# A change to a kernel

A Trainium2 kernel in raw Bass. Each change is traced through the code before it is run; then its result is given, and at the end why.

## The inputs

From the reference program:

~~~python
D_MODEL = 1024
BATCH = 1
SEQ = 256
DEPTH = 2
PLE_DIM = 256
EPS = 1e-6
N_ATTN_HEADS = 8
N_BUCKETS = 32
MAX_DISTANCE = 128
SC_WIDTH = D_MODEL // 2
CONV_WIDTH = 3
SWA_HEADS = N_ATTN_HEADS
SWA_KV_HEADS = 2
SWA_HEAD_DIM = (D_MODEL // 2) // SWA_HEADS
SWA_WINDOW = 128
SWA_BLOCK = 128
SWA_Q_WIDTH = SWA_HEADS * SWA_HEAD_DIM
SWA_KV_WIDTH = SWA_KV_HEADS * SWA_HEAD_DIM
D_IN_EVEN = 3 * SC_WIDTH + SWA_Q_WIDTH + 2 * SWA_KV_WIDTH
MOBA_HEADS = N_ATTN_HEADS
MOBA_HEAD_DIM = D_MODEL // MOBA_HEADS
MOBA_BLOCK = 256
MOBA_TOPK = 3
MOBA_Q_CHUNK = 32
D_FF = ((8 * D_MODEL // 3 + 127) // 128) * 128
N_EXPERTS = 8
TOP_K = 2
D_FF_EXPERT = 7 * D_MODEL // 2
N_EVEN = (DEPTH + 1) // 2
N_ODD = DEPTH // 2
kernel_name = "hybrid_conv_swa_moba_moe_trunk"
_drawn_inputs = setup_inputs
def setup_inputs(seed: int = 0) -> dict:
    key = jax.random.key(seed)
    ks = iter(jax.random.split(key, 40))
    f32 = jnp.float32
    def dense(shape, fan_in):
        return jax.random.normal(next(ks), shape, f32) * (fan_in ** -0.5)
    def gain(shape):
        return 1.0 + 0.05 * jax.random.normal(next(ks), shape, f32)
    return {
        "x": jax.random.normal(next(ks), (BATCH, SEQ, D_MODEL), f32),
        "p": jax.random.normal(next(ks), (DEPTH, BATCH, SEQ, PLE_DIM), f32),
        "rel_bias": 0.5 * jax.random.normal(next(ks), (N_BUCKETS, N_ATTN_HEADS), f32),
        "final_norm": gain((D_MODEL,)),
        "e_norm_mix": gain((N_EVEN, D_MODEL)),
        "e_w_in": dense((N_EVEN, D_MODEL, D_IN_EVEN), D_MODEL),
        "e_conv_w": dense((N_EVEN, CONV_WIDTH, SC_WIDTH), CONV_WIDTH),
        "e_sinks": 0.5 * jax.random.normal(next(ks), (N_EVEN, SWA_HEADS), f32),
        "e_w_out": dense((N_EVEN, SC_WIDTH + SWA_Q_WIDTH, D_MODEL), SC_WIDTH + SWA_Q_WIDTH),
        "e_norm_ffn": gain((N_EVEN, D_MODEL)),
        "e_ffn_gate": dense((N_EVEN, D_MODEL, D_FF), D_MODEL),
        "e_ffn_up": dense((N_EVEN, D_MODEL, D_FF), D_MODEL),
        "e_ffn_down": dense((N_EVEN, D_FF, D_MODEL), D_FF),
        "e_norm_ple": gain((N_EVEN, D_MODEL)),
        "e_ple_gate": dense((N_EVEN, D_MODEL, D_MODEL), D_MODEL),
        "e_ple_proj": dense((N_EVEN, PLE_DIM, D_MODEL), PLE_DIM),
        "o_norm_mix": gain((N_ODD, D_MODEL)),
        "o_w_qkv": dense((N_ODD, D_MODEL, 3 * D_MODEL), D_MODEL),
        "o_w_o": dense((N_ODD, D_MODEL, D_MODEL), D_MODEL),
        "o_norm_ffn": gain((N_ODD, D_MODEL)),
        "o_router": dense((N_ODD, D_MODEL, N_EXPERTS), D_MODEL),
        "o_exp_gate": dense((N_ODD, N_EXPERTS, D_MODEL, D_FF_EXPERT), D_MODEL),
        "o_exp_up": dense((N_ODD, N_EXPERTS, D_MODEL, D_FF_EXPERT), D_MODEL),
        "o_exp_down": dense((N_ODD, N_EXPERTS, D_FF_EXPERT, D_MODEL), D_FF_EXPERT),
        "o_norm_ple": gain((N_ODD, D_MODEL)),
        "o_ple_gate": dense((N_ODD, D_MODEL, D_MODEL), D_MODEL),
        "o_ple_proj": dense((N_ODD, PLE_DIM, D_MODEL), PLE_DIM),
    }
def setup_inputs(seed=0):
    import zlib
    import numpy as np
    out = dict(_drawn_inputs(seed))
    spreads = {}
    factors = {'e_sinks': 4.742, 'o_norm_ple': 66.872, 'e_norm_ple': 3.262, 'o_norm_mix': 2.96}
    for name, (base, spread) in spreads.items():
        noise = np.random.default_rng([zlib.crc32(name.encode()), seed]).standard_normal(out[name].shape)
        drawn = base * np.exp(spread * noise) if base else spread * noise
        out[name] = jnp.asarray(drawn.astype(out[name].dtype))
    for name, factor in factors.items():
        out[name] = (out[name] * factor).astype(out[name].dtype)
    return out
~~~

## The kernel

This version passes the check below. Parts that the changes do not touch are left out, as marked.

~~~python
from contextlib import ExitStack
import numpy as np
import concourse.bass as bass
from concourse import mybir
# ... lines 5 to 10 stand in the diff
P = 128
SEQ, D, HEADS, BUCKETS, PLE = 256, 1024, 8, 32, 256
TT = SEQ // P
KC = D // P
EPS = 1e-6
HALF = 512
MASKED = -1e30
DIAGS = 3 * P
SC = D // 2
SWA_D, SWA_KV, SWA_WINDOW = 64, 2, 128
MOBA_D = D // HEADS
D_FF = 2816
PAIRS = D_FF // (2 * P)
EXPERTS, TOP_K, D_FFE = 8, 2, 3584
BLOCKS = D_FFE // HALF
EXTRA = 3
JOBS = EXPERTS + EXTRA
# ... lines 28 to 37 left out
JOB_TILES = 6 * BLOCKS
# ... lines 39 to 42 left out
C_EIDX = C_BEFORE + EXPERTS * EXPERTS
C_END = C_EIDX + EXPERTS
# ... lines 45 to 64 left out
def trunk(nc, x, p, rel_bias, final_norm, e_norm_mix, e_w_in, e_conv_w, e_sinks, e_w_out,
          e_norm_ffn, e_ffn_gate, e_ffn_up, e_ffn_down, e_norm_ple, e_ple_gate, e_ple_proj,
          o_norm_mix, o_w_qkv, o_w_o, o_norm_ffn, o_router, o_exp_gate, o_exp_up, o_exp_down,
          o_norm_ple, o_ple_gate, o_ple_proj, consts, onehots, out):
# ... lines 69 to 74 stand in the diff
        def sem(name):
            return ctx.enter_context(nc.semaphore(name))
        raw = sb("raw", [P, RAW, TILE])
        w_hi = sb("w_hi", [P, SPLIT, TILE], F32R)
        w_lo = sb("w_lo", [P, SPLIT, TILE], F32R)
        h = sb("h", [P, TT, D])
        xn = sb("xn", [P, TT, D])
        x_hi = sb("x_hi", [P, KC, SEQ], F32R)
        x_lo = sb("x_lo", [P, KC, SEQ], F32R)
        m_hi = sb("m_hi", [P, KC, SEQ], F32R)
        m_lo = sb("m_lo", [P, KC, SEQ], F32R)
# ... lines 86 to 90 left out
        zeros_r = sb("zeros_r", [P, P], F32R)
# ... lines 92 to 103 left out
        work = sb("work", [P, 6 * D])
# ... lines 105 to 107 left out
        p_raw = work[:, 5 * D:6 * D].rearrange("p (l t n) -> p l t n", l=2, t=TT)
        q0T = work[:, 0:D].rearrange("p (j t) -> p j t", j=4)
        k0T = work[:, D:D + SEQ]
        v0 = work[:, D + SEQ:D + 2 * SEQ].rearrange("p (t n) -> p t n", t=TT)
        c_sb = work[:, 1536:2048].rearrange("p (j t) -> p j t", j=2)
        cu = work[:, 2048:2048 + 4 * (SEQ + 2)].rearrange("p (j t) -> p j t", j=4)
        conv_y = work[:, 3200:3712].rearrange("p (j t) -> p j t", j=2)
        conv_a = work[:, 3712:4224].rearrange("p (j t) -> p j t", j=2)
        q1T = work[:, 0:2 * D].rearrange("p (j t) -> p j t", j=HEADS)
        k1T = work[:, 2 * D:4 * D].rearrange("p (j t) -> p j t", j=HEADS)
        v1 = work[:, 4 * D:6 * D].rearrange("p (t n) -> p t n", t=TT)
# ... lines 119 to 124 stand in the diff
        place = work[:, 3 * D + 4 * P:3 * D + 6 * P]
        route = work[:, 4 * D:5 * D]
        logitT = work[0:EXPERTS, 5 * D:5 * D + SEQ]
        hid_hi = [m_hi[:, 2 * i:2 * i + 2] for i in range(2)]
        hid_lo = [m_lo[:, 2 * i:2 * i + 2] for i in range(2)]
        hidT_hi = m_hi[:, 0:2].rearrange("p a (b s) -> p (a b) s", b=2)
        hidT_lo = m_lo[:, 0:2].rearrange("p a (b s) -> p (a b) s", b=2)
# ... lines 132 to 137 stand in the diff
        bank = [ctx.enter_context(nc.psum_tensor(f"bank{i}", [P, HALF], F32)) for i in range(8)]
        tile_loaded = [sem(f"tile_loaded{i}") for i in range(RAW)]
        hi_made, lo_made, tile_used = sem("hi_made"), sem("lo_made"), sem("tile_used")
        x_loaded, cst_loaded = [sem("x_loaded0"), sem("x_loaded1")], sem("cst_loaded")
        diag_in_loaded, aux_loaded = sem("diag_in_loaded"), sem("aux_loaded")
        first_gain_loaded = sem("first_gain_loaded")
        gain_loaded = [sem("gain_loaded0"), sem("gain_loaded1")]
        diag_ready, diag_copied = sem("diag_ready"), sem("diag_copied")
        diag_stored = [sem("diag_stored0"), sem("diag_stored1")]
        bias_loaded = [sem("bias_loaded0"), sem("bias_loaded1")]
        taps_ready, taps_made = sem("taps_ready"), sem("taps_made")
        pT_ready, p_hi_made, p_lo_made = sem("pT_ready"), sem("p_hi_made"), sem("p_lo_made")
        r_hi_made, r_lo_made = sem("r_hi_made"), sem("r_lo_made")
        memsets_done = sem("memsets_done")
        h_ready, squares_made, xn_ready = sem("h_ready"), sem("squares_made"), sem("xn_ready")
        xT_ready, x_hi_made, x_lo_made = sem("xT_ready"), sem("x_hi_made"), sem("x_lo_made")
        vec_step = sem("vec_step")
        q0_made, kv0_made, c_made, b_made = sem("q0_made"), sem("kv0_made"), sem("c_made"), sem("b_made")
        conv_hi_made, conv_lo_made, conv_made = sem("conv_hi_made"), sem("conv_lo_made"), sem("conv_made")
        qkv1_made = sem("qkv1_made")
        scores_ready, negmax_ready, exp_made = sem("scores_ready"), sem("negmax_ready"), sem("exp_made")
        probs_ready, probT_ready, probT_made = sem("probs_ready"), sem("probT_ready"), sem("probT_made")
        oT_ready, oT_hi_made, oT_lo_made = sem("oT_ready"), sem("oT_hi_made"), sem("oT_lo_made")
        silu_made, hid_made = sem("silu_made"), sem("hid_made")
        hid_hi_made, hid_lo_made = sem("hid_hi_made"), sem("hid_lo_made")
        gated_made = sem("gated_made")
        sig_made, proj_made = sem("sig_made"), sem("proj_made")
        logitT_ready, logitT_made = sem("logitT_ready"), sem("logitT_made")
        logits_ready, route_exp_ready, route_exp_made = sem("logits_ready"), sem("route_exp_ready"), sem("route_exp_made")
        chosen_ready, ranks_ready, jobs_ready = sem("chosen_ready"), sem("ranks_ready"), sem("jobs_ready")
        pick_made, gather_ready, xg_hi_made, xg_lo_made = sem("pick_made"), sem("gather_ready"), sem("xg_hi_made"), sem("xg_lo_made")
        job_read = sem("job_read")
        pickT_ready, place_made = sem("pickT_ready"), sem("place_made")
# ... lines 171 to 177 stand in the diff
        def last_job(eng):
            eng.wait_ge(jobs_ready, 1)
            return eng.value_load(job_int[0:1, 3:4], min_val=EXPERTS - 1, max_val=JOBS - 1)
        def each_job(eng, body):
            with eng.Fori(0, EXPERTS - 1) as j:
                body(j)
            last = last_job(eng)
            with eng.If(last > EXPERTS - 1):
                with eng.Fori(EXPERTS - 1, last) as j:
                    body(j)
            body(last, last=True)
            return last + 1
# ... lines 190 to 210 left out
        def _(sp):
# ... lines 212 to 270 left out
            nj = last_job(sp) + 1
# ... lines 272 to 276 left out
            for q in range(4):
                t, cols = q // 2, slice(q % 2 * HALF, (q % 2 + 1) * HALF)
                sp.wait_ge(xn_ready, 4 * 6 + q + 1)
                sp.dma_start(out[0, t * P:(t + 1) * P, cols], xn[:, t, cols]).then_inc(out_stored, 16)
            sp.wait_ge(out_stored, 16 * 4)
        @block.gpsimd
        def _(pool):
# ... lines 284 to 289 left out
            pool.dma_start(sink[:, :], bass.AP(tensor=e_sinks.tensor, offset=0, ap=[[0, P], [1, HEADS]])).then_inc(aux_loaded, 16)
# ... lines 291 to 295 left out
            def store_diagonals(layer):
                pool.dma_start(diag_dram[layer], diag[:, layer * DIAGS:(layer + 1) * DIAGS].unsqueeze(1)
                               .broadcast_to((HEADS, P, DIAGS))).then_inc(diag_stored[layer], 16)
            def load_bias(layer):
                pool.wait_ge(diag_stored[layer], 16)
                for first, col, n in ((P, 0, P), (0, P, 2 * P)):
                    pool.dma_start(bias[:, :, col:col + n],
                                   bass.AP(tensor=diag_dram.tensor, offset=layer * HEADS * P * DIAGS + P - 1 + first,
                                           ap=[[DIAGS - 1, P], [P * DIAGS, HEADS], [1, n]])).then_inc(bias_loaded[layer], 16)
            pool.wait_ge(diag_copied, 2)
            store_diagonals(0)
            load_bias(0)
# ... lines 308 to 316 stand in the diff
               .then_inc(first_gain_loaded, 16)
            act.dma_start(cst[:, :], consts).then_inc(cst_loaded, 16)
            def split(n, slot=None, rounds=None):
                slot = n % RAW if slot is None else slot
                rounds = n // RAW if rounds is None else rounds
                act.wait_ge(tile_loaded[slot], 16 * rounds + 16)
                act.activation(w_hi[:, slot % SPLIT], raw[:, slot], ACT.Copy).then_inc(hi_made, 1)
# ... lines 324 to 328 left out
            def norm(i, between):
                for t in range(TT):
                    for half in range(2):
                        act.wait_ge(*((h_ready, 4 * (i - 1) + 2 * t + half + 1) if i else (x_loaded[t], 16)))
                        at = slice(half * HALF, (half + 1) * HALF)
# ... lines 334 to 338 left out
                for g, half, t, b in norm_groups(i):
                    act.wait_ge(xT_ready, 4 * i + g + 1)
                    act.activation(x_hi[:, 4 * half:4 * half + 4, t * P:(t + 1) * P],
                                   b[:, :].rearrange("p (c t) -> p c t", c=4), ACT.Copy).then_inc(x_hi_made, 1)
            def attention(layer, lead, extra):
# ... lines 344 to 353 left out
                def output(hd):
                    act.wait_ge(oT_ready, first + hd + 1)
                    dst, src = head_out(layer, hd, m_hi)
                    act.activation(dst, src, ACT.Copy).then_inc(oT_hi_made, 1)
# ... lines 358 to 360 left out
                for hd in range(HEADS):
# ... lines 362 to 367 left out
                    act.activation(probT[:, hd % 2], bank[6][:, 0:DIAGS], ACT.Copy).then_inc(probT_made, 1)
# ... lines 369 to 371 left out
            def split_q(n):
                act.wait_ge(tile_loaded[n], 16)
                for dst, src in zip(by_group(w_hi[:, n], True), by_group(raw[:, n], False)):
                    ins = act.activation(dst, src, ACT.Copy)
                ins.then_inc(hi_made, 1)
# ... lines 377 to 379 left out
            for l in range(2):
                act.wait_ge(diag_ready, l + 1)
                act.activation(diag[:, l * DIAGS:(l + 1) * DIAGS], bank[2 + l][0:HEADS, 0:DIAGS], ACT.Copy).then_inc(diag_copied, 1)
            step(Q0_T)
            act.wait_ge(tile_used, Q0_T + 2)
            for j in range(4):
                act.activation(q0T[:, j], bank[j][:, 0:SEQ], ACT.Copy).then_inc(q0_made, 1)
            split(Q0_T + 1 + SPLIT)
            act.wait_ge(tile_used, KV_T + 1)
            act.activation(k0T, bank[4][:, 0:SEQ], ACT.Copy).then_inc(kv0_made, 1)
            act.activation(v0, bank[5][:, 0:SEQ].rearrange("p (t n) -> p t n", t=TT), ACT.Copy).then_inc(kv0_made, 1)
            split(KV_T + SPLIT)
            act.wait_ge(taps_ready, 1)
            act.activation(conv_w[:, :], bank[1][:, 0:12], ACT.Copy).then_inc(taps_made, 1)
            for l in range(2):
                act.wait_ge(pT_ready, l + 1)
                act.activation(p_hi[:, l], bank[6 + l][:, :].rearrange("p (c t) -> p c t", c=2), ACT.Copy).then_inc(p_hi_made, 1)
            act.activation(r_hi[:, :, :], r_raw[:, :, :], ACT.Copy).then_inc(r_hi_made, 1)
# ... lines 398 to 402 left out
            def conv_tile(n):
                act.wait_ge(tile_used, CONV_T + n + 1)
                i, part = n // 3, n % 3
                if part == 0:
                    if i:
                        act.wait_ge(conv_made, 1)
                    act.activation(c_sb, bank[(3 * i) % 4][:, :].rearrange("p (j t) -> p j t", j=2), ACT.Copy).then_inc(c_made, 1)
                if part == 2:
                    act.wait_ge(conv_made, i + 1)
                    act.activation(m_hi[:, 2 * i:2 * i + 2], conv_a, ACT.Copy).then_inc(conv_hi_made, 1)
# ... lines 413 to 418 left out
            def ffn_up(n, i, parity, slot, rounds):
# ... lines 420 to 424 left out
                act.activation(hid_hi[parity], hid.rearrange("p (j t) -> p j t", j=2), ACT.Copy).then_inc(hid_hi_made, 1)
# ... lines 426 to 429 left out
            with act.Fori(0, (PAIRS - 1) // 2) as r:
# ... lines 431 to 433 left out
                    step(n + 2 + 6 * r, (n + 2) % RAW, rounds(n + 2) + r)
            def sigmoids(done, n):
                for b in range(4):
# ... lines 437 to 442 stand in the diff
            sigmoids(2, PLE0_T + 4)
            norm(3, lambda: step(PLE0_T + 3))
            load_table(2, ACT.Exp)
# ... lines 446 to 451 stand in the diff
                else:
                    dst, src = v1[:, :, pair * 2 * P:(pair + 1) * 2 * P], bank[i % 4][:, :].rearrange("p (t n) -> p t n", t=TT)
                act.activation(dst, src, ACT.Copy).then_inc(qkv1_made, 1)
# ... lines 455 to 466 left out
            act.activation(logitT, bank[0][0:EXPERTS, 0:SEQ], ACT.Copy).then_inc(logitT_made, 1)
# ... lines 468 to 473 left out
            for b in range(4):
                act.activation(proj1[:, b], bank[b][:, :], ACT.Copy).then_inc(proj_made, 1)
            def gathered(j):
                for half in range(2):
                    act.wait_ge(gather_ready, 2 * j + (half + 1))
                    act.activation(x_hi[:, 4 * half:4 * half + 4, 0:P],
                                   bank[4 + half][:, :].rearrange("p (c t) -> p c t", c=4), ACT.Copy).then_inc(xg_hi_made, 1)
            def expert(j, last=False):
# ... lines 482 to 489 left out
                def silu_of():
                    act.activation(silu, bank[0][:, :], ACT.Silu).then_inc(e_silu_made, 1)
                def hidT_of(b):
                    act.wait_ge(hidT_ready, BLOCKS * j + b + 1)
                    act.activation(hidT_hi, bank[2][:, :].rearrange("p (c t) -> p c t", c=4), ACT.Copy).then_inc(hidT_hi_made, 1)
                st(0)
# ... lines 496 to 520 stand in the diff
            load_table(4, ACT.Sigmoid)
            n = GATE1_T + JOB_TILES * nj
            norm(5, lambda: step(n - 1, (GATE1_T - 1) % RAW, (GATE1_T - 1 + SPLIT) // RAW + (JOB_TILES // RAW) * nj))
            step(n, GATE1_T % RAW, (GATE1_T + SPLIT) // RAW + (JOB_TILES // RAW) * nj)
# ... lines 525 to 527 left out
        @block.tensor
        def _(pe):
            def three(dst, stat_hl, mov_hl, start, stop, tick=None):
                for i, (a, b) in enumerate(PASSES):
                    mm = pe.matmul(dst, stat_hl[a], mov_hl[b], start=start and i == 0, stop=stop and i == 2)
                if tick is not None:
                    mm.then_inc(tick, 1)
# ... lines 535 to 572 left out
            def norm(i):
                for g, half, t, b in norm_groups(i):
                    pe.wait_ge(xn_ready, 4 * i + g + 1)
                    for c in range(4):
                        at = (4 * half + c) * P
                        mm = pe.transpose(b[:, c * P:(c + 1) * P], xn[:, t, at:at + P], ident)
                    mm.then_inc(xT_ready, 1)
            def attention(layer, qT_of, kT_of, v_of, lead, extra, out_tile):
# ... lines 581 to 605 left out
                for hd in range(HEADS):
# ... lines 607 to 611 left out
                    for c in range(3):
                        mm = pe.transpose(bank[6][:, c * P:(c + 1) * P], score[:, a % 2, c * P:(c + 1) * P], ident)
# ... lines 614 to 665 left out
            for l in range(2):
                for c in range(2):
                    for t in range(TT):
                        mm = pe.transpose(bank[6 + l][:, c * SEQ + t * P:c * SEQ + (t + 1) * P],
# ... lines 670 to 681 left out
            for b in range(4, 8):
                for q in range(4):
                    pe.matmul(bank[b][:, q * P:(q + 1) * P], zeros_r[:, :], zeros_r[:, :], start=q == 0, stop=False,
                              skip_group_check=True)
            def acc_down(n, a, slot, last):
                wait_tile(n)
                w = w_tile(slot, D)
                for b in range(4):
                    t, half = b // 2, b % 2
                    for kk in range(2):
                        for i, (s, m) in enumerate(PASSES):
                            mm = pe.matmul(bank[4 + b][:, :], a[s][:, kk, t * P:(t + 1) * P],
                                           w[m][:, kk, half * HALF:(half + 1) * HALF], start=False,
                                           stop=last and (kk, i) == (1, 2), skip_group_check=True)
                    if b == 3:
                        mm.then_inc(tile_used, 1)
                    elif last:
                        mm.then_inc(sum_ready, 1)
# ... lines 700 to 710 left out
            def gate(i, n, at):
# ... lines 712 to 748 left out
            for t in range(TT):
                mm = pe.transpose(bank[4][:, t * EXPERTS:(t + 1) * EXPERTS], logitT[:, t * P:(t + 1) * P],
                                  cst[0:EXPERTS, C_IDENT:C_IDENT + EXPERTS])
            mm.then_inc(logits_ready, 1)
# ... lines 753 to 755 left out
            tri, ones = cst[:, C_TRI:C_TRI + P], cst[:, C_ONES:C_ONES + P]
            chosen = [route[:, 64 + 8 * t:72 + 8 * t] for t in range(TT)]
            pe.matmul(bank[5][:, 0:8], tri, chosen[0], start=True, stop=True)
            pe.matmul(bank[5][:, 8:16], tri, chosen[1], start=True, stop=False)
# ... lines 760 to 776 stand in the diff
            def expert(j, last=False):
                def up(k, b=None):
                    for i in range(4):
                        if b is not None and i == 2:
                            turn(b - 1)
                        n = MOE_T + k + i
                        wait_tile(n + JOB_TILES * j if b is None else n + JOB_TILES * j + 6 * b)
                        if b is None and i < 2:
                            pe.wait_ge(xg_lo_made, 2 * j + (i + 1))
                        w = w_tile(n, HALF)
# ... lines 787 to 793 stand in the diff
                        wait_tile(n + JOB_TILES * j if b is None else n + JOB_TILES * j + 6 * b)
                        w = w_tile(n, D)
                        for half in range(2):
# ... lines 797 to 803 stand in the diff
                            elif stop and i:
                                mm.then_inc(y_ready, 1)
                def turn(b):
                    pe.wait_ge(e_hid_made, BLOCKS * j + b + 1)
                    for c in range(4):
# ... lines 809 to 837 stand in the diff
            steps = [0]
            def link(ins):
                ins.then_inc(vec_step, 1)
                steps[0] += 1
                ve.wait_ge(vec_step, steps[0])
            def split(n, slot=None):
                slot = n % RAW if slot is None else slot % RAW
                ve.wait_ge(hi_made, n + 1)
                ve.tensor_tensor(w_lo[:, slot % SPLIT], raw[:, slot], w_hi[:, slot % SPLIT], ALU.subtract).then_inc(lo_made, 1)
            def norm(i, between=None):
# ... lines 848 to 856 left out
                for half, t in QUARTERS if i < 6 else [(half, t) for t in range(TT) for half in range(2)]:
                    at = slice(half * HALF, (half + 1) * HALF)
                    ve.scalar_tensor_tensor(out=xn[:, t, at], in0=h[:, t, at], scalar=rstd[:, t:t + 1], in1=gain[:, i % 2, at],
                                            op0=ALU.mult, op1=ALU.mult).then_inc(xn_ready, 1)
# ... lines 861 to 864 left out
                for g, half, t, b in norm_groups(i):
                    ve.wait_ge(x_hi_made, 4 * i + g + 1)
                    at = (slice(None), slice(4 * half, 4 * half + 4), slice(t * P, (t + 1) * P))
                    ve.tensor_tensor(x_lo[at], b[:, :].rearrange("p (c t) -> p c t", c=4), x_hi[at],
                                     ALU.subtract).then_inc(x_lo_made, 1)
            def add_banks(first, done, n):
                for t in range(TT):
                    for half in range(2):
                        wait_sum(ve, done, 2 * t + half, n)
                        at = h[:, t, half * HALF:(half + 1) * HALF]
                        ve.tensor_tensor(at, at, bank[first + 2 * t + half][:, :], ALU.add).then_inc(h_ready, 1)
            def attention(layer, scale, lead, extra):
                first = layer * HEADS
                def maxima(hd):
# ... lines 879 to 890 left out
                    else:
                        ve.tensor_scalar(st[:, 1, :], st[:, 0, :], -1.0, None, ALU.mult).then_inc(negmax_ready, 1)
                def output(hd):
                    ve.wait_ge(oT_hi_made, first + hd + 1)
                    dst, src = head_out(layer, hd, m_lo)
                    ve.tensor_tensor(dst, src, head_out(layer, hd, m_hi)[0], ALU.subtract).then_inc(oT_lo_made, 1)
# ... lines 897 to 899 left out
                for hd in range(HEADS):
# ... lines 901 to 907 left out
                    ve.tensor_scalar(s[:, P:DIAGS], s[:, P:DIAGS], st[:, 4, 1:2], None, ALU.mult).then_inc(probs_ready, 1)
# ... lines 909 to 914 left out
            ve.memset(zeros_r[:, :].bitcast(F32), 0.0).then_inc(memsets_done, 1)
# ... lines 916 to 918 left out
            def split_q(n):
                ve.wait_ge(hi_made, n + 1)
                for dst, src, hi in zip(by_group(w_lo[:, n], True), by_group(raw[:, n], False), by_group(w_hi[:, n], True)):
                    ins = ve.tensor_tensor(dst, src, hi, ALU.subtract)
# ... lines 923 to 942 left out
            def conv_tile(n):
# ... lines 944 to 946 left out
                if part == 1:
                    ve.wait_ge(c_made, i + 1)
                    link(ve.tensor_tensor(cu[:, 2 * i:2 * i + 2, 2:SEQ + 2], c_sb, ps, ALU.mult))
                    for tap in range(3):
                        for j in range(2):
                            src, w = cu[:, 2 * i + j, tap:tap + SEQ], conv_w[:, 4 * tap + 2 * i + j:4 * tap + 2 * i + j + 1]
                            if tap == 0:
                                ins = ve.tensor_scalar(conv_y[:, j], src, w, None, ALU.mult)
                            else:
                                ins = ve.scalar_tensor_tensor(out=conv_y[:, j], in0=src, scalar=w, in1=conv_y[:, j],
# ... lines 957 to 976 left out
            def hidden_lo(i, parity):
                ve.wait_ge(hid_hi_made, i + 1)
                ve.tensor_tensor(hid_lo[parity], hid.rearrange("p (j t) -> p j t", j=2), hid_hi[parity],
                                 ALU.subtract).then_inc(hid_lo_made, 1)
# ... lines 981 to 994 left out
            def embed(l, proj):
                for t in range(TT):
                    for half in range(2):
                        b = 2 * t + half
                        ve.wait_ge(sig_made, 4 * l + b + 1)
                        ve.tensor_tensor(sig[:, b], sig[:, b], proj(b), ALU.mult).then_inc(gated_made, 1)
                        ve.wait_ge(gated_made, 4 * l + b + 1)
                        at = h[:, t, half * HALF:(half + 1) * HALF]
                        ve.tensor_tensor(at, at, sig[:, b], ALU.add).then_inc(h_ready, 1)
# ... lines 1004 to 1021 left out
            E = EXPERTS
            R = lambda a, n: route[:, a:a + n]
# ... lines 1024 to 1026 left out
            rank = R(48, 16).rearrange("p (t e) -> p t e", t=TT)
            chosen = R(64, 16).rearrange("p (t e) -> p t e", t=TT)
            gate = R(80, 16).rearrange("p (t e) -> p t e", t=TT)
            pos1 = R(96, 16).rearrange("p (t e) -> p t e", t=TT)
            den, rden = R(112, 2), R(114, 2)
            over, orank, eid = R(116, 8), R(124, 8), R(144, 4)
# ... lines 1033 to 1039 left out
            eidx = cst[:, C_EIDX:C_END]
# ... lines 1041 to 1043 left out
            ve.tensor_scalar(negtop, top, -1.0, None, ALU.mult).then_inc(route_exp_ready, 1)
            for t in range(TT):
                mine = logit[:, t].unsqueeze(2).broadcast_to((P, E, E))
# ... lines 1047 to 1052 left out
            ve.tensor_scalar(chosen, rank, TOP_K - 0.5, None, ALU.is_lt).then_inc(chosen_ready, 1)
            ve.wait_ge(chosen_ready, 1)
            ve.wait_ge(route_exp_made, 2)
            link(ve.tensor_tensor(ex, ex, chosen, ALU.mult))
            link(ve.tensor_reduce(den, ex, AX, ALU.add))
            link(ve.reciprocal(rden, den))
            for t in range(TT):
                link(ve.tensor_scalar(gate[:, t], ex[:, t], rden[:, t:t + 1], None, ALU.mult))
            ve.wait_ge(ranks_ready, 1)
            ve.tensor_scalar(over, bank[5][:, 2 * E:3 * E], P + 0.5, None, ALU.is_gt)
            link(ve.scalar_tensor_tensor(out=pos1, in0=bank[5][:, 0:2 * E].rearrange("p (t e) -> p t e", t=TT),
                                         scalar=1.0, in1=chosen, op0=ALU.add, op1=ALU.mult))
# ... lines 1065 to 1077 stand in the diff
                    ve.wait_ge(xg_hi_made, 2 * j + (half + 1))
# ... lines 1079 to 1089 stand in the diff
                    split(n + JOB_TILES * j if b is None else n + JOB_TILES * j + 6 * b, n)
                def hidden_of(k, b, looped):
                    n = MOE_T + k + 1 + JOB_TILES * j
                    ve.wait_ge(tile_used, n + 6 * b if looped else n)
                    ve.wait_ge(e_silu_made, BLOCKS * j + b + 1)
                    ve.tensor_tensor(hid, silu, bank[1][:, :], ALU.mult).then_inc(e_hid_made, 1)
                def hidT_of(b):
                    ve.wait_ge(hidT_hi_made, BLOCKS * j + b + 1)
                    ve.tensor_tensor(hidT_lo, bank[2][:, :].rearrange("p (c t) -> p c t", c=4), hidT_hi,
                                     ALU.subtract).then_inc(hidT_lo_made, 1)
# ... lines 1100 to 1110 stand in the diff
                    lo(0, b)
# ... lines 1112 to 1117 stand in the diff
                    gathered(j + 1)
# ... lines 1119 to 1129 stand in the diff
            ve.tensor_reduce(orank, tmp, AX, ALU.add)
            link(ve.tensor_reduce(eid[:, 3:4], over, AX, ALU.add))
            for o in range(EXTRA):
                ins = ve.scalar_tensor_tensor(out=is_o[:, o], in0=orank, scalar=float(o), in1=over, op0=ALU.is_equal, op1=ALU.mult)
            link(ins)
            link(ve.tensor_scalar(eid[:, 3:4], eid[:, 3:4], float(EXPERTS - 1), None, ALU.add))
            link(ve.tensor_tensor(eid_terms, is_o, eidx.unsqueeze(1).broadcast_to((P, EXTRA, E)), ALU.mult))
            for q, of in enumerate((pos1, gate)):
                for t in range(TT):
                    ins = ve.tensor_tensor(terms[:, q, t], is_o, of[:, t].unsqueeze(1).broadcast_to((P, EXTRA, E)), ALU.mult)
            link(ins)
            ve.tensor_reduce(eid[:, 0:EXTRA], eid_terms, AX, ALU.add)
            link(ve.tensor_reduce(sums, terms, AX, ALU.add))
            ve.tensor_scalar(jobs[:, E:JOBS, 0].rearrange("p o t -> p t o"), sums[:, 0], -1.0 - P, None, ALU.add)
# ... lines 1144 to 1151 stand in the diff
            embed(1, lambda b: proj1[:, b])
            norm(6)
_INS = ["x", "p", "rel_bias", "final_norm", "e_norm_mix", "e_w_in", "e_conv_w", "e_sinks", "e_w_out",
        "e_norm_ffn", "e_ffn_gate", "e_ffn_up", "e_ffn_down", "e_norm_ple", "e_ple_gate", "e_ple_proj",
# ... lines 1156 to 1169 left out
~~~

## The check

Each version is built for the chip and then run in the instruction-level simulator with its race detector on. The run must end, and the outputs must be finite and agree with the reference within bounds. A version can fail by a data race, a semaphore race, a deadlock, NaN or inf, wrong values, a read of memory that it has not written, or a refusal by the build. The simulator fills memory that was never written with NaN and refuses most reads of bytes that still belong to an earlier tile.

## Change 1, to the kernel above

~~~diff
--- before.py
+++ after.py
@@ -5,6 +5,7 @@
 F32 = mybir.dt.float32
 F32R = mybir.dt.float32r
 I32 = mybir.dt.int32
+U32 = mybir.dt.uint32
 ALU = mybir.AluOpType
 ACT = mybir.ActivationFunctionType
 AX = mybir.AxisListType.X
@@ -69,6 +70,8 @@
     gains = [e_norm_mix[0:1], e_norm_ffn[0:1], e_norm_ple[0:1], o_norm_mix[0:1], o_norm_ffn[0:1],
              o_norm_ple[0:1], final_norm.rearrange("(a d) -> a d", a=1)]
     diag_dram = nc.dram_tensor("diag_scratch", (2, HEADS, P, DIAGS), F32, kind="Internal").ap()
+    xg_dram = nc.dram_tensor("xg_scratch", (JOBS * P, D), F32, kind="Internal").ap()
+    y_dram = nc.dram_tensor("y_scratch", (JOBS * P, D), F32, kind="Internal").ap()
     with ExitStack() as ctx:
         def sb(name, shape, dt=F32):
             return ctx.enter_context(nc.sbuf_tensor(name, shape, dt))
@@ -119,6 +122,9 @@
         silu = work[:, 0:HALF]
         hid = work[:, HALF:2 * HALF]
         sig = work[:, 2 * D:4 * D].rearrange("p (b n) -> p b n", b=4)
+        xg_sb = work[:, D:2 * D]
+        zero_rows = work[:, 4 * D:5 * D]
+        y_of = [[xn[:, 0], xn[:, 1]], [work[:, D:2 * D], work[:, 5 * D:6 * D]]]
         y_sb = work[:, 2 * D:3 * D]
         pick = work[:, 3 * D:3 * D + 2 * P].rearrange("p (t s) -> p t s", t=TT)
         pick_g = work[:, 3 * D + 2 * P:3 * D + 4 * P].rearrange("p (t s) -> p t s", t=TT)
@@ -132,6 +138,8 @@
         jobs = sb("jobs", [P, JOBS + 1, 2, TT])
         job = sb("job", [P, 1, 2, TT])
         job_int = sb("job_int", [1, 4], I32)
+        row_of = sb("row_of", [P, TOP_K, TT], U32)
+        gate_of = sb("gate_of", [P, TOP_K, TT])
         table_probe = sb("table_probe", [1, 5])
         ident = cst[:, C_IDENT:C_IDENT + P]
         iota = cst[:, C_IOTA:C_IOTA + P]
@@ -171,7 +179,10 @@
         e_silu_made, e_hid_made = sem("e_silu_made"), sem("e_hid_made")
         hidT_ready, hidT_hi_made, hidT_lo_made = sem("hidT_ready"), sem("hidT_hi_made"), sem("hidT_lo_made")
         y_ready = sem("y_ready")
-        y_made, scatter_ready, scatter_added = sem("y_made"), sem("scatter_ready"), sem("scatter_added")
+        y_made, scatter_ready = sem("y_made"), sem("scatter_ready")
+        zero_rows_made, xg_zeroed, rows_made = sem("zero_rows_made"), sem("xg_zeroed"), sem("rows_made")
+        xg_scattered, xg_loaded = sem("xg_scattered"), sem("xg_loaded")
+        y_stored, y_rows_stored, y_gathered = sem("y_stored"), sem("y_rows_stored"), sem("y_gathered")
         out_stored = sem("out_stored")
         sum_ready = sem("sum_ready")
         block = ctx.enter_context(nc.Block())
@@ -308,9 +319,30 @@
             store_diagonals(1)
             pool.wait_ge(negmax_ready, HEADS)
             load_bias(1)
+            def route_rows():
+                pool.wait_ge(xg_zeroed, 16)
+                pool.wait_ge(rows_made, 1)
+                for k in range(TOP_K):
+                    for t in range(TT):
+                        pool.indirect_dma_start(xg_dram, bass.IndirectOffsetOnAxis(ap=row_of[:, k, t:t + 1], axis=0),
+                                                xn[:, t], None).then_inc(xg_scattered, 16)
+                pool.wait_ge(xg_scattered, 16 * TOP_K * TT)
+                pool.wait_ge(y_rows_stored, 1)
+                for k in range(TOP_K):
+                    for t in range(TT):
+                        pool.indirect_dma_start(y_of[k][t], None, y_dram,
+                                                bass.IndirectOffsetOnAxis(ap=row_of[:, k, t:t + 1], axis=0))\
+                            .then_inc(y_gathered, 16)
             for i in range(2, 7):
                 pool.wait_ge(xn_ready, 4 * (i - 1))
                 load_gain(i)
+                if i == 3:
+                    pool.memset(zero_rows, 0.0).then_inc(zero_rows_made, 1)
+                    pool.wait_ge(zero_rows_made, 1)
+                    pool.dma_start(xg_dram.rearrange("(j p) d -> p j d", p=P),
+                                   zero_rows.unsqueeze(1).broadcast_to((P, JOBS, D))).then_inc(xg_zeroed, 16)
+                if i == 5:
+                    route_rows()
         @block.scalar
         def _(act):
             act.dma_start(gain[:, 0], bass.AP(tensor=gains[0].tensor, offset=gains[0].offset, ap=[[0, P], [1, D]]))\
@@ -437,6 +469,9 @@
                     wait_sum(act, done, b, n)
                     act.activation(sig[:, b], bank[4 + b][:, :], ACT.Sigmoid).then_inc(sig_made, 1)
             norm(2, lambda: step(PLE0_T - 1))
+            act.wait_ge(zero_rows_made, 1)
+            act.dma_start(y_dram[(EXPERTS - 1) * P:, :].rearrange("(j p) d -> p j d", p=P),
+                          zero_rows.unsqueeze(1).broadcast_to((P, EXTRA + 1, D))).then_inc(y_stored, 16)
             for i in range(3):
                 step(PLE0_T + i)
             load_table(1, ACT.Sigmoid)
@@ -446,6 +481,9 @@
             split(PLE0_T + 4 + SPLIT)
             def qkv_tile(i):
                 act.wait_ge(tile_used, QKV_T + i + 1)
+                if i == 2:
+                    act.wait_ge(xg_zeroed, 16)
+                    act.wait_ge(y_stored, 16)
                 pair, part = i // 3, i % 3
                 if part < 2:
                     dst, src = (q1T, k1T)[part][:, 2 * pair:2 * pair + 2], bank[i % 4][:, :].rearrange("p (j t) -> p j t", j=2)
@@ -496,25 +534,39 @@
                 st(1)
                 silu_of()
                 st(2)
-                act.wait_ge(pickT_ready, j + 1)
-                act.activation(place, bank[3][:, 0:2 * P], ACT.Copy).then_inc(place_made, 1)
-                with act.Fori(1, BLOCKS) as b:
+                if last:
+                    act.wait_ge(y_stored, 16 * j + 16)
+                    act.sem_inc(y_rows_stored, 1)
+                    act.wait_ge(pickT_ready, 1)
+                    act.activation(place, bank[3][:, 0:2 * P], ACT.Copy).then_inc(place_made, 1)
+                def block(b):
                     for k in range(-3, 0):
                         st(k, b)
+                    act.wait_ge(e_hid_made, BLOCKS * j + b)
                     silu_of()
                     hidT_of(b - 1)
                     for k in range(3):
                         st(k, b)
+                with act.Fori(1, 4) as b:
+                    block(b)
+                if not last:
+                    act.wait_ge(xg_scattered, 16 * TOP_K * TT)
+                    act.dma_start(xg_sb, xg_dram[bass.ds((j + 1) * P, P), :]).then_inc(xg_loaded, 16)
+                with act.Fori(4, BLOCKS) as b:
+                    block(b)
                 hidT_of(BLOCKS - 1)
                 st(JOB_TILES - 3)
                 if not last:
                     gathered(j + 1)
                 st(JOB_TILES - 2)
+                act.wait_ge(y_stored, 16 * j + 16)
                 for half in range(2):
                     act.wait_ge(*((tile_used, done + (MOE_T + JOB_TILES)) if half else (y_ready, j + 1)))
                     act.activation(y_sb[:, half * HALF:(half + 1) * HALF], bank[6 + half][:, :], ACT.Copy).then_inc(y_made, 1)
                 if not last:
                     st(JOB_TILES - 1)
+                    act.wait_ge(y_made, 2 * j + 2)
+                    act.dma_start(y_dram[bass.ds(j * P, P), :], y_sb).then_inc(y_stored, 16)
             gathered(0)
             split(PROJ1_T + SPLIT)
             nj = each_job(act, expert)
@@ -760,17 +812,23 @@
             pe.matmul(bank[5][:, 8:16], ones, chosen[0], start=False, stop=True)
             pe.matmul(bank[5][:, 16:24], ones, chosen[0], start=True, stop=False)
             pe.matmul(bank[5][:, 16:24], ones, chosen[1], start=False, stop=True).then_inc(ranks_ready, 1)
-            def gather(j):
-                pe.wait_ge(pick_made, j + 1)
+            def gather_first():
+                pe.wait_ge(pick_made, 1)
                 for c in range(KC):
                     for t in range(TT):
                         mm = pe.matmul(bank[4 + c // 4][:, (c % 4) * P:(c % 4 + 1) * P], xn[:, t, c * P:(c + 1) * P],
                                        pick[:, t], start=t == 0, stop=t == TT - 1)
                     if c % 4 == 3:
                         mm.then_inc(gather_ready, 1)
+            def turn_rows(j):
+                pe.wait_ge(xg_loaded, 16 * j)
+                for c in range(KC):
+                    mm = pe.transpose(bank[4 + c // 4][:, (c % 4) * P:(c % 4 + 1) * P], xg_sb[:, c * P:(c + 1) * P], ident)
+                    if c % 4 == 3:
+                        mm.then_inc(gather_ready, 1)
             def scatter(j):
                 pe.wait_ge(y_made, 2 * j + 2)
-                pe.wait_ge(place_made, j + 1)
+                pe.wait_ge(place_made, 1)
                 for q in range(4):
                     pe.matmul(bank[2 + q][:, :], place[:, (q // 2) * P:(q // 2 + 1) * P],
                               y_sb[:, (q % 2) * HALF:(q % 2 + 1) * HALF], start=True, stop=True).then_inc(scatter_ready, 1)
@@ -787,7 +845,7 @@
                         for kk in range(4):
                             three(bank[i // 2][:, :], both(XHL, ALL, 4 * (i % 2) + kk, slice(0, P)), both(w, ALL, kk),
                                   (i % 2, kk) == (0, 0), (i % 2, kk) == (1, 3), tile_used if kk == 3 else None)
-                def down(k, b, prev, stop):
+                def down(k, b, prev, start, stop):
                     pe.wait_ge(hidT_lo_made, BLOCKS * j + prev + 1)
                     for i in range(2):
                         n = MOE_T + k + i
@@ -797,7 +855,8 @@
                             for kk in range(2):
                                 for q, (s, m) in enumerate(PASSES):
                                     mm = pe.matmul(bank[6 + half][:, :], (hidT_hi, hidT_lo)[s][:, 2 * i + kk, :],
-                                                   w[m][:, kk, half * HALF:(half + 1) * HALF], start=False,
+                                                   w[m][:, kk, half * HALF:(half + 1) * HALF],
+                                                   start=start and (i, kk, q) == (0, 0, 0),
                                                    stop=stop and (i, kk, q) == (1, 1, 2), skip_group_check=True)
                             if half:
                                 mm.then_inc(tile_used, 1)
@@ -809,29 +868,27 @@
                         mm = pe.transpose(bank[2][:, c * P:(c + 1) * P], hid[:, c * P:(c + 1) * P], ident)
                     mm.then_inc(hidT_ready, 1)
                 up(0)
-                scatter(j)
-                for half in range(2):
-                    for q in range(4):
-                        pe.matmul(bank[6 + half][:, q * P:(q + 1) * P], zeros_r[:, :], zeros_r[:, :], start=q == 0,
-                                  stop=False, skip_group_check=True)
-                pe.wait_ge(scatter_added, 4 * j + 2)
-                for t in range(TT):
-                    mm = pe.transpose(bank[3][:, t * P:(t + 1) * P], pick_g[:, t], ident)
-                mm.then_inc(pickT_ready, 1)
-                with pe.Fori(1, BLOCKS) as b:
+                if last:
+                    pe.wait_ge(pick_made, 2)
+                    for t in range(TT):
+                        mm = pe.transpose(bank[3][:, t * P:(t + 1) * P], pick_g[:, t], ident)
+                    mm.then_inc(pickT_ready, 1)
+                pe.wait_ge(e_silu_made, BLOCKS * j + 1)
+                up(-2, 1)
+                pe.wait_ge(y_stored, 16 * j + 16)
+                down(2, 1, 0, True, False)
+                with pe.Fori(2, BLOCKS) as b:
                     up(-2, b)
-                    down(2, b, b - 1, False)
+                    down(2, b, b - 1, False, False)
                 turn(BLOCKS - 1)
                 if not last:
-                    pe.wait_ge(scatter_added, 4 * j + 4)
-                    gather(j + 1)
-                down(JOB_TILES - 2, None, BLOCKS - 1, True)
+                    turn_rows(j + 1)
+                down(JOB_TILES - 2, None, BLOCKS - 1, False, True)
             down_tile(PROJ1_T, PHL, 0, 0, True, True, chunks=(1,))
-            gather(0)
+            gather_first()
             pe.wait_ge(proj_made, 4)
             nj = each_job(pe, expert)
-            pe.wait_ge(scatter_added, 4 * nj)
-            scatter(nj)
+            scatter(nj - 1)
             gate(5, GATE1_T + JOB_TILES * nj, GATE1_T)
         @block.vector
         def _(ve):
@@ -1065,13 +1122,14 @@
             for t in range(TT):
                 ve.tensor_scalar(jobs[:, 0:E, 0, t], pos1[:, t], -1.0, None, ALU.add)
                 link(ve.tensor_copy(jobs[:, 0:E, 1, t], gate[:, t]))
-            def picks(j):
+            def picks(j, gated):
                 ve.tensor_copy(job[:, :, :, :], jobs[:, bass.ds(j, 1), :, :]).then_inc(job_read, 1)
-                ve.wait_ge(job_read, j + 1)
+                ve.wait_ge(job_read, 1 + gated)
                 for t in range(TT):
-                    ve.tensor_scalar(pick_g[:, t], iota, job[:, 0, 0, t:t + 1], job[:, 0, 1, t:t + 1], ALU.is_equal, ALU.mult)
-                for t in range(TT):
-                    ins = ve.tensor_scalar(pick[:, t], iota, job[:, 0, 0, t:t + 1], None, ALU.is_equal)
+                    if gated:
+                        ins = ve.tensor_scalar(pick_g[:, t], iota, job[:, 0, 0, t:t + 1], job[:, 0, 1, t:t + 1], ALU.is_equal, ALU.mult)
+                    else:
+                        ins = ve.tensor_scalar(pick[:, t], iota, job[:, 0, 0, t:t + 1], None, ALU.is_equal)
                 ins.then_inc(pick_made, 1)
             def gathered(j):
                 for half in range(2):
@@ -1079,11 +1137,16 @@
                     at = x_lo[:, 4 * half:4 * half + 4, 0:P]
                     ve.tensor_tensor(at, bank[4 + half][:, :].rearrange("p (c t) -> p c t", c=4),
                                      x_hi[:, 4 * half:4 * half + 4, 0:P], ALU.subtract).then_inc(xg_lo_made, 1)
-            def scattered(j, quarters, last=False):
-                for q in quarters:
-                    ve.wait_ge(scatter_ready, 4 * j + (q + 1))
+            def scattered():
+                for q in range(4):
+                    ve.wait_ge(scatter_ready, q + 1)
                     at = h[:, q // 2, (q % 2) * HALF:(q % 2 + 1) * HALF]
-                    ve.tensor_tensor(at, at, bank[2 + q][:, :], ALU.add).then_inc(h_ready if last else scatter_added, 1)
+                    ve.tensor_tensor(at, at, bank[2 + q][:, :], ALU.add).then_inc(h_ready, 1)
+            def add_rows(t, k):
+                if (t, k) == (0, 0):
+                    ve.wait_ge(y_gathered, 16 * TOP_K * TT)
+                link(ve.scalar_tensor_tensor(out=h[:, t], in0=y_of[k][t], scalar=gate_of[:, k, t:t + 1], in1=h[:, t],
+                                             op0=ALU.mult, op1=ALU.add))
             def expert(j, last=False):
                 def lo(k, b=None):
                     n = MOE_T + k + SPLIT
@@ -1100,11 +1163,9 @@
                 for k in range(3):
                     lo(k)
                 hidden_of(3, 0, False)
-                scattered(j, range(4))
-                if not last:
-                    ve.wait_ge(place_made, j + 2)
-                    picks(j + 1)
-                with ve.Fori(1, BLOCKS) as b:
+                if last:
+                    picks(j, True)
+                def block(b):
                     for k in range(-3, 0):
                         lo(k, b)
                     hidT_of(b - 1)
@@ -1112,6 +1173,14 @@
                     hidden_of(1, b, True)
                     lo(1, b)
                     lo(2, b)
+                if last:
+                    for b in range(1, BLOCKS):
+                        block(b)
+                        if b > BLOCKS - 5:
+                            add_rows(*divmod(b - (BLOCKS - 4), 2))
+                else:
+                    with ve.Fori(1, BLOCKS) as b:
+                        block(b)
                 hidT_of(BLOCKS - 1)
                 lo(JOB_TILES - 3)
                 if not last:
@@ -1119,11 +1188,8 @@
                 lo(JOB_TILES - 2)
                 if not last:
                     lo(JOB_TILES - 1)
-            picks(0)
+            picks(0, False)
             split(OUT1_T + 3 + SPLIT)
-            ve.memset(y_sb[:, 0:HALF], 0.0).then_inc(y_made, 1)
-            ve.memset(y_sb[:, HALF:D], 0.0).then_inc(y_made, 1)
-            ve.memset(place, 0.0).then_inc(place_made, 1)
             gathered(0)
             split(PROJ1_T + SPLIT)
             link(ve.tensor_tensor(tmp, before, over.unsqueeze(1).broadcast_to((P, E, E)), ALU.mult))
@@ -1144,8 +1210,29 @@
             ve.tensor_copy(jobs[:, E:JOBS, 1].rearrange("p o t -> p t o"), sums[:, 1])
             link(ve.memset(jobs[:, JOBS], -1.0))
             ve.tensor_copy(job_int[:, :], eid[0:1, :]).then_inc(jobs_ready, 1)
+            spill = R(672, 16).rearrange("p (t e) -> p t e", t=TT)
+            home = R(688, 16).rearrange("p (t e) -> p t e", t=TT)
+            mine = R(704, 32).rearrange("p (k t e) -> p k t e", k=TOP_K, t=TT)
+            picked = R(736, 32).rearrange("p (k t e) -> p k t e", k=TOP_K, t=TT)
+            gated = R(768, 32).rearrange("p (k t e) -> p k t e", k=TOP_K, t=TT)
+            shift, rows = R(800, 8), R(808, 4).rearrange("p (k t) -> p k t", k=TOP_K)
+            ve.tensor_scalar(spill, pos1, P + 0.5, None, ALU.is_gt)
+            for k in range(TOP_K):
+                ve.tensor_scalar(mine[:, k], rank, float(k), None, ALU.is_equal)
+            link(ve.tensor_tensor(shift, orank, eidx, ALU.subtract))
+            link(ve.scalar_tensor_tensor(out=home, in0=shift.unsqueeze(1).broadcast_to((P, TT, E)), scalar=float(EXPERTS - 1),
+                                         in1=spill, op0=ALU.add, op1=ALU.mult))
+            link(ve.tensor_tensor(home, home, eidx.unsqueeze(1).broadcast_to((P, TT, E)), ALU.add))
+            link(ve.scalar_tensor_tensor(out=home, in0=home, scalar=float(P), in1=pos1, op0=ALU.mult, op1=ALU.add))
+            for k in range(TOP_K):
+                ve.tensor_tensor(picked[:, k], mine[:, k], home, ALU.mult)
+                ins = ve.tensor_tensor(gated[:, k], mine[:, k], gate, ALU.mult)
+            link(ins)
+            ve.tensor_reduce(gate_of[:, :, :], gated, AX, ALU.add)
+            link(ve.tensor_reduce(rows, picked, AX, ALU.add))
+            ve.tensor_scalar(row_of[:, :, :], rows, -1.0, None, ALU.add).then_inc(rows_made, 1)
             nj = each_job(ve, expert)
-            scattered(nj, range(4), last=True)
+            scattered()
             norm(5)
             split(GATE1_T + SPLIT - 1 + JOB_TILES * nj, GATE1_T + SPLIT - 1)
             split(GATE1_T + SPLIT + JOB_TILES * nj, GATE1_T + SPLIT)
~~~

### Trace

1. Hunks in order.
 - `U32` alias; DRAM scratch `xg_dram` and `y_dram`, each 11*128 = 1408 rows of 1024.
 - Views `xg_sb` = work[D:2D], `zero_rows` = work[4D:5D], `y_of` = two xn halves, work[D:2D], work[5D:6D].
 - `row_of` and `gate_of`, 16 bytes each per partition; eight semaphores added, `scatter_added` removed.
 - Pool: memset, zeroing of xg, row scatter, row gather.
 - Scalar: zeroing of y rows 896 to 1407, waits in `qkv_tile`, split block loop, xg load, y store.
 - PE: `gather_first`, `turn_rows`, `start` in `down`, one final scatter.
 - Vector: `picks(j, gated)`, `add_rows`, unrolled last job, row arithmetic; y_sb and place memsets removed.

2. Zeroing. At i == 3 Pool has waited for xn_ready 8, so norms 0 and 1 are written. Could `zero_rows` (4096:5120) still be in use? `conv_a` ends at 4224, but its readers precede m, the out projection, h and norm 1. The next printed writer is v1 in `qkv_tile` at i = 2, behind `act.wait_ge(xg_zeroed, 16)` and `act.wait_ge(y_stored, 16)`. Both DMAs wait for zero_rows_made first. Shapes: y rows from 7*128 give 4 blocks, equal to EXTRA + 1.

3. Row numbers. pos1 is 1-based. Unspilled: home = eidx, row = eidx*128 + pos1 - 1. Spilled: (orank - eidx + 7) + eidx = orank + 7, so row = (orank+7)*128 + pos1 - 1. With pos1 = 129, orank = 0: 896 + 128 = 1024, which is row 0 of job 8, matching the job table's `-1.0 - P`. 512 assignments allow at most 3 experts above 128, so the largest row is below 1408. `mine` picks ranks 0 and 1, both chosen, so pos1 is nonzero. The R slots run from 672 to 812, inside 1024; the older slots' upper end is partly in omitted lines. Integers are far below 2^24, so the uint32 output is exact.

4. Scatter. `pool.wait_ge(rows_made, 1)` follows norm 4 on Vector, so xn is complete. Four DMAs share xg_scattered, but every waiter asks for the full 64, which no partial set can meet. Each token has its own row, so no index repeats. The Trainium skill warns against repeated destinations; none arise.

5. xg load. Job 0 loads rows 128:256 and raises xg_loaded to 16; `turn_rows(1)` waits 16. Job j gives 16(j+1). Is xg_sb overwritten while PE reads it? Scalar's `gathered(j)` waited gather_ready 2j+2, raised by the transposes, before job j issues its load. hid ends at column 1024, so it does not touch xg_sb. Banks 4 and 5 were read by both splits before xg_lo_made, which `up(0)` awaits.

6. PE without the old waits. Removing scatter_added 4j+2 also removed the ordering between silu(0) reading bank 0 and block 1 writing it. The new `pe.wait_ge(e_silu_made, BLOCKS * j + 1)` supplies that. For b = 2, bank 0: `down(2, 1, 0, ...)` waits hidT_lo(0), which follows Scalar's hidT(0), which follows silu(1) in `block`. A middle trip b = 4 works likewise: down(2,3,2) implies silu(3). The next job's bank 0 is covered by hidT_lo(6). Bank 1 is covered by `turn(b-1)` waiting e_hid_made before i = 2 writes.

7. Banks 6 and 7. Zero matmuls are replaced by `start=start and (i, kk, q) == (0, 0, 0)`, hit once per half, and each write covers the full 512 columns and 128 partitions. Could job j clear a bank Scalar still copies? `pe.wait_ge(y_stored, 16 * j + 16)` needs the store of job j-1, which waited for y_made 2j. For j = 0 the value 16 comes from the zero DMA, and up(0) has already waited on the gathered copies.

8. y stores. Values: zero DMA 16, store 0 reaches 32, store 6 reaches 128. Scalar waits 16j+16 before rewriting y_sb, so only one store is in flight and increments cannot substitute for each other. Job 7, when not last, overwrites its zero rows after that wait. The last job makes no store; its rows stay zero, and its result comes through place. So no gathered row is unwritten or counted twice.

9. Final scatter. y_made rises by 2 per job with the memsets gone; scatter(nj-1) waits 2nj, the total. place is made once, after pick_made 2 and pickT_ready 1. job_read waits are 1 then 2. Banks 2 to 5 are free: hidT_lo(6), place_made and xg_lo_made were all met earlier.

10. Gather targets. Pool starts after `act.sem_inc(y_rows_stored, 1)`, issued after y_stored 16j+16. Readers of xn (gather_first, the scatter DMAs) and xg_sb (the last turn_rows) finished, since Scalar consumed their results before. work[5D:6D] held v1, p_raw and logitT, all consumed before routing. Vector waits y_gathered 64 at b = 3, then `add_rows` visits (0,0), (0,1), (1,0), (1,1) for b = 3..6. The norm 5 write of xn on Vector comes after. The place of proj1 is defined in omitted lines.

11. Deadlock. Scalar's `e_hid_made, BLOCKS*j + b` asks for hidden(b-1); at b = 1 Vector's hidden(0) needs only silu(0) and four up tiles. At b = 4 it needs silu(3) and block 3's up tiles, whose splits precede. Last job: PE waits pick_made 2, Vector issues picks after hidden(0), Scalar then gets pickT; no loop back. Pool's load of gain 6 waits behind route_rows, but gain 5 was issued before it and norm 6 comes later.

12. Counters under loops. `link` counts statically; in `expert` it occurs only in the unrolled last body, emitted once, not inside Fori. Vector's integer b gives the same tile numbers as the loop register.

13. Legality. Pool touches no PSUM; transposes and matmuls write PSUM from SBUF; indirect DMAs issue from Pool. DRAM offsets reach (j+1)*128 with j+1 at most 10, inside 11 blocks. How the builder bounds the register expression is not visible.

14. Weighing: no fault was followed to a failure. The riskiest access is the gather into xn and xg_sb; `pool.wait_ge(y_rows_stored, 1)` closes it after the y_stored and gather_ready chain. Remaining doubt lies in omitted views and builder handling of dynamic offsets. A pass is expected.

Verdict before the run: it passes the check (chance of passing: 77 in 100).

### Result

The version passed the check. It also gave the right result on a Trainium2 chip.

## Why change 1 passed

A near version failed with a data race:

~~~text
PsumBankConflict: PSUM bank conflict (core 0): PE WRITE(bank0) and the earlier Activation READ(bank0) both use PSUM bank 0, partitions 0-31, and nothing orders them: the earlier instruction is Activation instruction #257 and engine PE is only synchronized with Activation instructions through #256.
Prior Instruction I-1079 : ACT Activation out=[dt.float32@work_set:[[6144, 128], [1, 512]]] in=[dt.float32@bank0_set:[[512, 128], [1, 512]], 0, 1, 0] func=ActivationFunctionType.Silu  update:S[e_silu_made]++1
[cut]
~~~

From that version to this one (the hunks that bear on the fault; 5 others are left out):

~~~diff
--- before.py
+++ after.py
@@ -869,4 +874,5 @@
                         mm = pe.transpose(bank[3][:, t * P:(t + 1) * P], pick_g[:, t], ident)
                     mm.then_inc(pickT_ready, 1)
+                pe.wait_ge(e_silu_made, BLOCKS * j + 1)
                 up(-2, 1)
                 pe.wait_ge(y_stored, 16 * j + 16)
~~~

The easiest place to break was bank 0 at the start of a job. `up(0)` fills banks 0 and 1, Scalar's `silu_of()` reads bank 0, then `up(-2, 1)` writes bank 0 again.

In the passing kernel before the change, PE stood at `pe.wait_ge(scatter_added, 4 * j + 2)`. Vector ran `scattered` only after `hidden_of(3, 0, False)`, which waits `e_silu_made`, so silu(0) was finished. The change removes that wait, and `pe.wait_ge(e_silu_made, BLOCKS * j + 1)` takes its place. A job adds 7 silus, so the value names the first silu of job j.

Later blocks need no such line: before `up(-2, b)`, the preceding `down` waits for `hidT_lo_made` of b-2, and Scalar issues `hidT_of(b - 2)` after silu(b-1).

The near version lacked the PE wait. Its message names a PE write and the Silu read I-1079 of bank 0, with PE synchronized only through #256 while the Silu is #257. As printed, it does not name the PE instruction or the trip; likely this is silu(0) against `up(-2, 1)`, where the added wait sits.

The rule is the Trainium skill's on PSUM: accesses by two engines to one bank and quadrant must be ordered by semaphore, else they can collide. The passing version also gave the right result on a chip; the near version on a chip was not run.

The trace in hindsight. Step 6 decided it: it saw that the removed `scatter_added` wait had ordered silu(0) against the next write of bank 0, named the line that now does so, and followed the later trips through `hidT_lo_made`. Steps 3, 10, 13 and 14 leave something to omitted lines or to the builder; the pass settles for this build that the dynamic DRAM slices are accepted, and no conflict was reported over the omitted views. Step 11 tested Scalar's `e_hid_made` wait only for deadlock. It did not ask what that line protects, which is the `silu` buffer between `hidden_of` and the next `silu_of()`; no run of a version without that wait alone is shown.

To carry over. When a change removes a PE wait along with the work it guarded, list every bank that the wait ordered indirectly through another engine, and find the line that now orders each reader before the next PE write.
